# A change to a kernel

A Trainium2 kernel in raw Bass. Each change is traced through the code before it is run; then its result is given, and at the end why.

## The inputs

From the reference program:

~~~python
D_MODEL = 1024
BATCH = 1
SEQ = 256
DEPTH = 1
CHUNK = 64
N_MEM = 256
EPS = 1e-6
ROPE_THETA = 10000.0
RET_HEADS = 4
RET_DK = 64
RET_DV = 128
SWA_HEADS = 4
SWA_KV_HEADS = 2
SWA_DH = 64
SWA_WINDOW = 128
SWA_WIN_CHUNKS = SWA_WINDOW // CHUNK
MEM_HEADS = 4
MEM_DH = 64
N_EXPERTS = 32
TOP_K = 4
D_EXPERT = D_MODEL
SWIGLU_LIMIT = 7.0
SWIGLU_ALPHA = 1.702
MOE_BLOCK = 256
RET_QK_W = RET_HEADS * RET_DK
RET_V_W = RET_HEADS * RET_DV
SWA_Q_W = SWA_HEADS * SWA_DH
SWA_KV_W = SWA_KV_HEADS * SWA_DH
MEM_Q_W = MEM_HEADS * MEM_DH
MEM_KV_W = 2 * MEM_HEADS * MEM_DH
MIX_WIDTH = RET_V_W + SWA_Q_W + MEM_Q_W
IN_SPLITS = (RET_QK_W, RET_QK_W, RET_V_W, RET_V_W, SWA_Q_W, SWA_KV_W, SWA_KV_W, MEM_Q_W)
IN_WIDTH = RET_QK_W * 2 + RET_V_W * 2 + SWA_Q_W + SWA_KV_W * 2 + MEM_Q_W
kernel_name = "hybrid_retention_swa_memory_moe_block"
_drawn_inputs = setup_inputs
def setup_inputs(seed: int = 0) -> dict:
    key = jax.random.key(seed)
    ks = jax.random.split(key, 24)
    f32 = jnp.float32
    nrm = lambda k, shape, s: jax.random.normal(k, shape, f32) * s
    gain = lambda k, shape: 1.0 + 0.02 * jax.random.normal(k, shape, f32)
    x = jax.random.normal(ks[0], (BATCH, SEQ, D_MODEL), f32)
    mem = jax.random.normal(ks[1], (BATCH, N_MEM, D_MODEL), f32)
    offsets = jax.random.randint(ks[2], (BATCH, 1), 0, 64, dtype=jnp.int32) * CHUNK
    positions = (offsets + jnp.arange(SEQ, dtype=jnp.int32)[None, :]).astype(jnp.int32)
    return {
        "x": x,
        "mem": mem,
        "positions": positions,
        "g_mix": gain(ks[3], (DEPTH, D_MODEL)),
        "g_mem": gain(ks[4], (DEPTH, D_MODEL)),
        "w_in": nrm(ks[5], (DEPTH, D_MODEL, IN_WIDTH), D_MODEL ** -0.5),
        "w_mem_kv": nrm(ks[6], (DEPTH, D_MODEL, MEM_KV_W), D_MODEL ** -0.5),
        "swa_q_gain": gain(ks[7], (DEPTH, SWA_DH)),
        "swa_k_gain": gain(ks[8], (DEPTH, SWA_DH)),
        "swa_sinks": nrm(ks[9], (DEPTH, SWA_HEADS), 0.5),
        "mem_q_gain": gain(ks[10], (DEPTH, MEM_DH)),
        "mem_k_gain": gain(ks[11], (DEPTH, MEM_DH)),
        "w_out": nrm(ks[12], (DEPTH, MIX_WIDTH, D_MODEL), MIX_WIDTH ** -0.5),
        "g_ffn": gain(ks[13], (DEPTH, D_MODEL)),
        "w_router": nrm(ks[14], (DEPTH, D_MODEL, N_EXPERTS), D_MODEL ** -0.5),
        "b_router": nrm(ks[15], (DEPTH, N_EXPERTS), 0.01),
        "w_up": nrm(ks[16], (DEPTH, N_EXPERTS, D_MODEL, 2 * D_EXPERT), D_MODEL ** -0.5),
        "b_up": nrm(ks[17], (DEPTH, N_EXPERTS, 2 * D_EXPERT), 0.01),
        "w_down": nrm(ks[18], (DEPTH, N_EXPERTS, D_EXPERT, D_MODEL), D_EXPERT ** -0.5),
        "b_down": nrm(ks[19], (DEPTH, N_EXPERTS, D_MODEL), 0.01),
    }
def setup_inputs(seed=0):
    import zlib
    import numpy as np
    out = dict(_drawn_inputs(seed))
    spreads = {}
    factors = {'g_mem': 7.977,
     'swa_q_gain': 19.191,
     'swa_k_gain': 27.685,
     'swa_sinks': 8.0,
     'mem_q_gain': 6.196,
     'mem_k_gain': 5.577,
     'b_up': 36.727,
     'b_down': 42.49,
     'g_ffn': 4.505,
     'b_router': 7.242}
    for name, (base, spread) in spreads.items():
        noise = np.random.default_rng([zlib.crc32(name.encode()), seed]).standard_normal(out[name].shape)
        drawn = base * np.exp(spread * noise) if base else spread * noise
        out[name] = __import__('jax').numpy.asarray(drawn.astype(out[name].dtype))
    for name, factor in factors.items():
        out[name] = (out[name] * factor).astype(out[name].dtype)
    return out
~~~

## The kernel

This version passes the check below. Parts that the changes do not touch are left out, as marked.

~~~python
from contextlib import ExitStack
import numpy as np
import concourse.bass as bass
from concourse import mybir
P = 128
CHUNK = 64
EPS = 1e-6
ROPE_THETA = 10000.0
RET_HEADS, RET_DV = 4, 128
SWA_HEADS, SWA_KV_HEADS = 4, 2
MEM_HEADS = 4
DH = 64
# ... lines 13 to 19 left out
SLOTS = 64
RING = 12
# ... lines 22 to 35 left out
CONST_COLS = 0
# ... lines 37 to 39 left out
KEPT_CONSTS, EARLY_CONSTS = CONST_AT["row"][1], CONST_AT["before"][1]
# ... lines 41 to 46 left out
def shape_constants(n_experts):
# ... lines 48 to 68 left out
    pair = np.arange(18) % (n_experts // 2)
    put("row", p[:, None] % n_experts - 2.0 * pair[None, :])
    return c
def layer_kernel(nc, x, mem, x_turned, mem_turned, positions, w_mq, w_in, w_mem_kv, small_params, w_out_rows, w_router, w_moe, b_up,
                 b_down, constants, out):
    _, S, D = x.shape
    E = w_router.shape[2]
    F = b_up.shape[2] // 2
    TILES = S // P
    KD = D // P
    KF = F // P
    PAIRS = E // 2
    BLOCKS = S // SLOTS
    N = 512
# ... lines 83 to 86 left out
    H2_BANKS, H2_LAST = (2, 7, 5, 6), 3
    ROUTE_BANKS = (2, 5)
    FIRST_GATHER_BANKS, GATHER_BANKS = (6, 7), (1, 3)
    DOWN_BANKS, TURN_BANKS, BACK_BANK = (0, 2), (0, 1), 2
    RESULT_BANKS = (4, 5, 6, 7)
    assert (S, D, F, E) == (256, 1024, 1024, P // 4) and mem.shape[1] == S
    MIX_CHUNKS = 8
    UP_CHUNKS = KD
    DOWN_CHUNKS = KF // 2
    PAIR_CHUNKS = UP_CHUNKS + DOWN_CHUNKS
    TWOS = PAIR_CHUNKS // 2
# ... lines 98 to 102 left out
    with ExitStack() as ctx:
        def sb(name, shape, dt=F32):
            return ctx.enter_context(nc.sbuf_tensor(name, shape, dt))
        def sem(name):
            return ctx.enter_context(nc.semaphore(name))
        psum = ctx.enter_context(nc.psum_tensor("psum", [P, 8, N], F32))
# ... lines 109 to 126 left out
        xy = carve(TILES * D).rearrange("p (t d) -> p t d", t=TILES)
        const = carve(KEPT_CONSTS)
        bup_rows = carve(N)
        gatesT = tiles(carve(TILES * P))
# ... lines 131 to 133 left out
        rs_ffn = carve(TILES)
        sel_and_gated = carve(2 * TILES * P)
        sel, gated = (tiles(a) for a in (sel_and_gated[:, 0:TILES * P], sel_and_gated[:, TILES * P:]))
        back = tiles(carve(TILES * P))
        expert_start = at[0]
        XT_cols, actT_cols, Y, sig = carve(KD * P), carve(KF * P), carve(D), carve(N)
# ... lines 140 to 154 left out
        logits, chosen, spared, powers, spots = (tiles(router[:, i * TILES * E:(i + 1) * TILES * E]) for i in range(5))
        iota_one = router[:, TILES * E * 5:]
        ones, before, small, late_const = borrowed(Y, P, P, 224, CONST_COLS - EARLY_CONSTS)
# ... lines 158 to 189 left out
        slots = [ring[:, s, :] for s in range(RING)]
        two_slots = [ring[:, s:s + 2, :].rearrange("p s c -> p (s c)") for s in range(0, RING, 2)]
# ... lines 192 to 217 left out
        ident = constant("ident")
# ... lines 219 to 227 left out
        two_in = [sem(f"two_in{d}") for d in range(TWOS)]
        fifth_in, seventh_in, ninth_in, tenth_half_in = (
            sem("fifth_in"), sem("seventh_in"), sem("ninth_in"), sem("tenth_half_in"))
        quarters_in = [sem(f"quarter_in{i}") for i in range(4)]
        half_used = sem("half_used")
        slot_used = sem("slot_used")
# ... lines 234 to 257 left out
            sem("cat_mem"), sem("cat_swa"), sem("ret_gated"), sem("ret_turned"), sem("cat_ret"))
        x2_half, h2_half, h2T_half, xt_first = sem("x2_half"), sem("h2_half"), sem("h2T_half"), sem("xt_first")
        mixed, x2_ready = sem("mixed"), sem("x2_ready")
        h2_turned, h2T_ready, routed, top_ready, top_exp = (
            sem("h2_turned"), sem("h2T_ready"), sem("routed"), sem("top_ready"), sem("top_exp"))
# ... lines 263 to 268 stand in the diff
        sig_ready, act_ready = sem("sig_ready"), sem("act_ready")
        up_done = sem("up_done")
        up_read = sem("up_read")
        gatesT_ready, bdown_used = sem("gatesT_ready"), sem("bdown_used")
        gated_turned, back_ready = sem("gated_turned"), sem("back_ready")
        act_turned, actT_ready = sem("act_turned"), sem("actT_ready")
        down_half, y_ready, combined, y_added = sem("down_half"), sem("y_ready"), sem("combined"), sem("y_added")
        def pair_used(q):
            return q * PAIR_CHUNKS + (MIX_CHUNKS + PAIR_CHUNKS)
        block = ctx.enter_context(nc.Block())
        def overflowing(eng):
            eng.wait_ge(count_ready, 1)
            return eng.value_load(count_i[0:1, 0:1], min_val=0, max_val=S) > SLOTS
        def further_blocks(eng, pair):
            with eng.Fori(0, BLOCKS - 1) as b:
                with eng.Fori(0, PAIRS) as p:
                    pair(b * PAIRS + p, p)
# ... lines 286 to 288 left out
        def _(sp):
            for i, (k0, k1) in enumerate(zip(FIRST_PIECES, FIRST_PIECES[1:])):
                if i > 0:
                    sp.dma_start(hT_and_gains[:, x_piece(i)], x_turned[:, x_piece(i)]).then_inc(xT_in[i], 16)
                part = slice((KD - k1) * N, (KD - k0) * N)
                sp.dma_start(w_group[3][:, part], w_in[3, :, part]).then_inc(swa_w_in[i], 16)
            for t in range(TILES):
                sp.dma_start(xy[:, t], x[0, t * P:(t + 1) * P, :]).then_inc(x_in[t], 16)
            sp.dma_start(pos_i, positions).then_inc(pos_in, 16)
            sp.dma_start(param, small_params).then_inc(params_in, 16)
            sp.dma_start(slots[0][:, 0:2048], w_mq).then_inc(w_mq_in, 16)
# ... lines 300 to 304 left out
            sp.dma_start(before, constants[:, KEPT_CONSTS:EARLY_CONSTS]).then_inc(const_in, 16)
# ... lines 306 to 309 left out
            def two_chunks(idx):
                return w_moe[bass.ds(idx, 1)].rearrange("o r c -> (o r) c")
            def chunk(n):
                return w_moe[n // 2, :, n % 2 * SLOT_COLS:(n % 2 + 1) * SLOT_COLS]
            def first_chunk(j):
                sp.dma_start(slots[j], chunk(j)).then_inc(two_in[j // 2], 16)
# ... lines 316 to 337 left out
            sp.wait_ge(routed, TILES)
            first_chunk(11)
            def wait_used(q, j):
                sp.wait_ge(slot_used, q * PAIR_CHUNKS + (MIX_CHUNKS - PAIR_CHUNKS + j + 1))
            def credit(d):
                for arrived in ((), (), (fifth_in,), (seventh_in,), (ninth_in,), (tenth_half_in, *quarters_in))[d]:
                    sp.sem_inc(arrived, 16)
            def second_pair():
                for j in range(HALVED):
                    for i in range(2):
# ... lines 348 to 352 left out
                        sp.dma_start(slots[j][:, part], chunk(PAIR_CHUNKS + j)[:, part]).then_inc(two_in[j // 2], 16)
                for j in range(HALVED, SINGLES):
                    wait_used(1, j)
                    sp.dma_start(slots[j], chunk(PAIR_CHUNKS + j)).then_inc(two_in[j // 2], 16)
                for d in range(SINGLES // 2, TWOS):
                    wait_used(1, 2 * d + 1)
                    sp.dma_start(two_slots[d], two_chunks(TWOS + d)).then_inc(two_in[d], 16)
                for d in range(TWOS):
                    credit(d)
            def pair(q, p):
                for d in range(TWOS):
# ... lines 364 to 369 stand in the diff
                    wait_used(q, 2 * d + 1)
                    sp.dma_start(two_slots[d], two_chunks(q * TWOS + d)).then_inc(two_in[d], 16)
                for d, arrived in ((2, ((two_in[2],), (fifth_in,))), (3, ((two_in[3],), (seventh_in,))),
                                   (4, ((two_in[4],), (ninth_in,))), (5, ((two_in[5], tenth_half_in), quarters_in))):
                    for i in range(2):
                        wait_used(q, 2 * d + i)
                        src = chunk(q * PAIR_CHUNKS + 2 * d + i)
                        size = SLOT_COLS // len(arrived[i])
                        for k, done in enumerate(arrived[i]):
                            part = slice(k * size, (k + 1) * size)
                            sp.dma_start(slots[2 * d + i][:, part], src[:, part]).then_inc(done, 16)
            def store_result():
                for n in range(2):
                    for t in range(TILES):
                        sp.wait_ge(y_added, 2 * n + t + 1)
# ... lines 385 to 392 stand in the diff
                store_result()
            with sp.Else():
                store_result()
            sp.wait_ge(out_written, 16 * 4)
        @block.gpsimd
        def _(pool):
            count = [0]
            def step(ins):
                count[0] += 1
                ins.then_inc(pool_step, 1)
                pool.wait_ge(pool_step, count[0])
            nc.gpsimd.memset(ones, 1.0).then_inc(ones_ready, 1)
            step(nc.gpsimd.memset(minus_half, -0.5))
            def root(name, summed, done, ss, rs, width):
                n = ss.shape[1]
                pool.wait_ge(summed, done)
                step(nc.gpsimd.tensor_scalar(ss, ss, 1.0 / width, EPS, ALU.mult, ALU.add))
# ... lines 410 to 417 left out
            for t in range(TILES):
                pool.wait_ge(squares["ffn"], t + 1)
                step(nc.gpsimd.tensor_scalar(ss_half[:, t:t + 1], ss_half[:, t:t + 1], 1.0 / D, EPS, ALU.mult, ALU.add))
            for t in range(TILES):
                pool.wait_ge(squares["ffn"], t + 3)
                step(nc.gpsimd.tensor_scalar(ss_ffn[:, t:t + 1], ss_half[:, 2 + t:3 + t], 1.0 / D, ss_half[:, t:t + 1],
                                             ALU.mult, ALU.add))
                nc.gpsimd.tensor_tensor(rs_ffn[:, t:t + 1], ss_ffn[:, t:t + 1], minus_half[:, 0:1], ALU.pow
                                        ).then_inc(rstd["ffn"], 1)
        @block.scalar
        def _(act):
            act.dma_start(hT_and_gains[:, x_piece(0)], x_turned[:, x_piece(0)]).then_inc(xT_in[0], 16)
            def row_squares(name, src, ss, arrived, other):
                for t in range(TILES):
                    act.wait_ge(arrived[t], 16)
# ... lines 433 to 436 left out
            row_squares("x", xy, ss_x, x_in, tmpB)
# ... lines 438 to 483 left out
            for h in range(MEM_HEADS):
                act.wait_ge(mem_max_ready, h + 1)
                for t in range(TILES):
                    c = 2 * h + t
                    nc.scalar.activation(memP[:, h, t], psum[:, HEAD_BANKS[h], t * 256:(t + 1) * 256], ACT.Exp, scale=SCALE,
                                         bias=mem_neg[:, c:c + 1], accum_out=mem_sum[:, c:c + 1]).then_inc(mem_exp, 1)
# ... lines 490 to 496 left out
            for h in range(SWA_HEADS):
                act.wait_ge(swa_max_ready, h + 1)
                for t, (lo, hi) in enumerate(((0, P), (P, 3 * P))):
                    c = 2 * h + t
                    nc.scalar.activation(swaP[:, h, lo:hi], swaP[:, h, lo:hi], ACT.Exp, bias=swa_neg[:, c:c + 1],
                                         accum_out=swa_sum[:, c:c + 1]).then_inc(swa_exp, 1)
                    nc.scalar.activation(swa_sink[:, c:c + 1], parameter("sinks")[:, h:h + 1], ACT.Exp,
                                         bias=swa_neg[:, c:c + 1]).then_inc(swa_exp, 1)
# ... lines 505 to 509 left out
            for t in range(TILES):
                act.wait_ge(ret_read, t + 1)
                nc.scalar.activation(tmpA[:, t * N:(t + 1) * N], psum[:, RET_O_BANKS[t]], ACT.Square
# ... lines 513 to 519 left out
            for n in range(4):
                act.dma_start(bup_rows[n * E:(n + 1) * E, :], b_up[0, :, n * N:(n + 1) * N]).then_inc(bup_in, 16)
# ... lines 522 to 524 left out
            for t in range(TILES):
                act.wait_ge(ret_turned, t + 1)
                nc.scalar.activation(catT[:, 0:4, t * P:(t + 1) * P], psum[:, 5 + t].rearrange("p (h n) -> p h n", h=4),
                                     ACT.Copy).then_inc(cat_ret, 1)
            def square_half(c):
                n, t = c // 2, c % 2
# ... lines 531 to 537 stand in the diff
            square_half(1)
            for t in range(TILES):
                square_half(2 + t)
                act.wait_ge(top_ready, t + 1)
                nc.scalar.activation(powers[:, t], logits[:, t], ACT.Exp, bias=top_neg[:, t:t + 1])
                nc.scalar.activation(top_g[:, t], top_v[:, t, 0:TOP_K], ACT.Exp, bias=top_neg[:, t:t + 1],
                                     accum_out=top_sum[:, t:t + 1]).then_inc(top_exp, 1)
# ... lines 545 to 551 stand in the diff
                    if i == 0:
# ... lines 553 to 560 stand in the diff
                                         psum[:, TURN_BANKS[i]].rearrange("p (k s) -> p k s", k=4), ACT.Copy
                                         ).then_inc(actT_ready, 1)
# ... lines 563 to 575 stand in the diff
        @block.vector
        def _(dve):
            V = nc.vector
            count = [0]
            def step(ins):
                count[0] += 1
                ins.then_inc(dve_step, 1)
                dve.wait_ge(dve_step, count[0])
            def turned_gain(dst, src, gain0, k0, kn, n):
                g = norm_gain[:, gain0 + k0:gain0 + k0 + kn].unsqueeze(2).to_broadcast([P, kn, n])
                return V.tensor_tensor(dst, src.rearrange("p (k n) -> p k n", k=kn), g, ALU.mult)
            for i, k in enumerate(reversed(range(KD))):
                if i in FIRST_PIECES:
                    dve.wait_ge(xT_in[FIRST_PIECES.index(i)], 16)
                V.tensor_scalar(hT[:, k], hT[:, k], norm_gain[:, k:k + 1], None, ALU.mult).then_inc(hT_ready, 1)
            dve.wait_ge(pos_in, 16)
            dve.wait_ge(const_in, 16 * 3)
            step(V.tensor_copy(posf, pos_i))
            for t in range(TILES):
                step(V.tensor_scalar(angle[:, 0, t], constant("inv"), posf[:, t:t + 1], None, ALU.mult))
            step(V.tensor_scalar(turns[:, 0], angle[:, 0], float(1 / (2 * np.pi)), ROUND, ALU.mult, ALU.add))
            step(V.tensor_scalar(turns[:, 1], angle[:, 0], float(1 / (2 * np.pi)), 0.25, ALU.mult, ALU.add))
            step(V.tensor_scalar(turns[:, 1], turns[:, 1], ROUND, None, ALU.add))
            step(V.tensor_scalar(turns[:], turns[:], ROUND, None, ALU.subtract))
            step(V.tensor_copy(angle[:, 1], angle[:, 0]))
            for part in (TWO_PI_HI, TWO_PI_MID, TWO_PI_LO):
                step(V.scalar_tensor_tensor(out=angle[:, 0:2], in0=turns[:], scalar=-part, in1=angle[:, 0:2],
                                            op0=ALU.mult, op1=ALU.add))
            step(V.tensor_scalar(angle[:, 1], angle[:, 1], float(np.pi / 2), None, ALU.add))
# ... lines 605 to 608 left out
            V.tensor_scalar(sin2[:, :, 0:32], angle[:, 2], -1.0, None, ALU.mult)
# ... lines 610 to 612 left out
            step(V.tensor_copy(swa_gain[:, 4:6], parameter("swa_k").unsqueeze(1).to_broadcast([P, 2, DH])))
            dve.wait_ge(rstd["x"], 1)
            for t in range(TILES):
                V.tensor_scalar(cosr[:, t], cos2[:, t], rs_x[:, t:t + 1], None, ALU.mult)
                last = V.tensor_scalar(sinr[:, t], sin2[:, t], rs_x[:, t:t + 1], None, ALU.mult)
            last.then_inc(rotation_ready, 1)
# ... lines 619 to 624 left out
            def head_sums(name, src, ss, done, n):
                dve.wait_ge(squares[name], done)
                V.tensor_reduce(ss, heads(src, n), AX_X, ALU.add).then_inc(sums[name], 1)
# ... lines 628 to 643 left out
            def rotate(dst, src, swapped, cos, sin, n):
                src, dst, swapped = heads(src, n), heads(dst, n), heads(swapped, n)
                for lo, hi in ((0, 32), (32, 64)):
                    last = V.tensor_tensor(swapped[:, :, lo:hi], src[:, :, 32 - lo:64 - lo],
# ... lines 648 to 669 left out
            def gate(t):
                dve.wait_ge(rg_sig, t + 1)
                V.scalar_tensor_tensor(out=rg[:, t], in0=psum[:, 3 + t], scalar=rs_x[:, t:t + 1], in1=rg[:, t],
                                       op0=ALU.mult, op1=ALU.mult).then_inc(rg_ready, 1)
# ... lines 674 to 688 left out
            for h in range(SWA_HEADS):
# ... lines 690 to 695 left out
                V.tensor_scalar(swa_neg[:, 2 * h:2 * h + 2], swa_max[:, 2 * h:2 * h + 2],
                                parameter("sinks")[:, h:h + 1], -1.0, ALU.max, ALU.mult).then_inc(swa_max_ready, 1)
            dve.wait_ge(decay_ready, RET_HEADS)
            for h in range(RET_HEADS):
# ... lines 700 to 702 left out
                V.scalar_tensor_tensor(out=retP[:, h], in0=psum[:, RET_BANKS[h], 0:3 * P], scalar=SCALE,
                                       in1=decay[:, h], op0=ALU.mult, op1=ALU.mult).then_inc(retP_ready, 1)
            for h in range(SWA_HEADS):
# ... lines 706 to 708 left out
                step(V.reciprocal(swa_inv[:, 2 * h:2 * h + 2], swa_inv[:, 2 * h:2 * h + 2]))
                for t, (lo, hi) in enumerate(((0, P), (P, 3 * P))):
                    V.tensor_scalar(swaP[:, h, lo:hi], swaP[:, h, lo:hi], swa_inv[:, 2 * h + t:2 * h + t + 1], None,
                                    ALU.mult).then_inc(swaP_ready, 1)
            for t in range(TILES):
                head_sums("ret", tmpA[:, t * N:(t + 1) * N], ss_ret[:, 4 * t:4 * t + 4], t + 1, 4)
            for t in range(TILES):
                dve.wait_ge(rstd["ret"], t + 1)
                o = tmpB[:, t * N:(t + 1) * N]
                step(V.tensor_tensor(heads(o, 4), heads(psum[:, RET_O_BANKS[t]], 4),
                                     per_head(rs_ret[:, 4 * t:4 * t + 4], 4, RET_DV), ALU.mult))
                V.tensor_tensor(o, o, rg[:, t], ALU.mult).then_inc(ret_gated, 1)
            def add_mixed(c):
                n, t = c // 2, c % 2
                dve.wait_ge(mixed, c + 1)
                parts = ((0, N, x2_ready),) if c < 3 else ((0, N // 2, x2_half), (N // 2, N, x2_ready))
                for lo, hi, ready in parts:
                    part = xy[:, t, n * N + lo:n * N + hi]
                    V.tensor_tensor(part, psum[:, MIXED_BANKS[c], lo:hi], part, ALU.add).then_inc(ready, 1)
            def take_h2(c):
                i, t = c // 2, c % 2
                if c == 3:
# ... lines 731 to 734 left out
                    turned_gain(hT[:, 6:8, t * P:(t + 1) * P], psum[:, H2_LAST, 0:2 * P], 2 * KD, 6, 2, P
# ... lines 736 to 740 left out
            def choose(t):
                dve.wait_ge(routed, t + 1)
                dve.wait_ge(rstd["ffn"], t + 1)
                step(V.scalar_tensor_tensor(out=logits[:, t], in0=psum[:, ROUTE_BANKS[t], 0:E], scalar=rs_ffn[:, t:t + 1],
                                            in1=parameter("b_router"), op0=ALU.mult, op1=ALU.add))
                step(V.max(top_v[:, t], logits[:, t]))
                step(V.memset(top_v[:, t, TOP_K:], GONE))
                step(V.match_replace(spared[:, t], top_v[:, t], logits[:, t], -GONE))
                V.tensor_scalar(chosen[:, t], spared[:, t], -GONE, None, ALU.is_equal).then_inc(chosen_ready, 1)
                V.tensor_scalar(top_neg[:, t:t + 1], top_v[:, t, 0:1], -1.0, None, ALU.mult).then_inc(top_ready, 1)
            def weigh(t):
                dve.wait_ge(top_exp, t + 1)
                step(V.reciprocal(top_inv[:, t:t + 1], top_sum[:, t:t + 1]))
                V.scalar_tensor_tensor(out=gates[:, t], in0=powers[:, t], scalar=top_inv[:, t:t + 1], in1=chosen[:, t],
                                       op0=ALU.mult, op1=ALU.mult).then_inc(gates_ready, 1)
            def build_whose(p):
# ... lines 757 to 762 stand in the diff
            add_mixed(1)
            take_h2(0)
            take_h2(1)
# ... lines 766 to 784 stand in the diff
                        last = V.tensor_scalar(sel[:, t, e * SLOTS:(e + 1) * SLOTS], constant("iota"),
                                               place[:, t, bass.ds(2 * q + e, 1)], rs_ffn[:, t:t + 1],
                                               ALU.is_equal, ALU.mult)
                last.then_inc(sel_ready, 1)
            def build_gated(q, p):
                for t in range(TILES):
                    for e in range(2):
                        last = V.tensor_scalar(gated[:, t, e * SLOTS:(e + 1) * SLOTS], constant("iota"),
                                               place[:, t, bass.ds(2 * q + e, 1)], gates[:, t, bass.ds(2 * p + e, 1)],
                                               ALU.is_equal, ALU.mult)
                last.then_inc(gated_ready, 1)
            def take_gathered(q, i, banks=GATHER_BANKS):
                dve.wait_ge(gathered, 2 * q + (i + 1))
                turned_gain(XT[:, 4 * i:4 * i + 4], psum[:, banks[i]], 2 * KD, 4 * i, 4, P).then_inc(xt_ready, 1)
            for b in range(BLOCKS):
                last = V.tensor_scalar(place[:, :, b * E:(b + 1) * E], spots, -1.0 - b * SLOTS, None, ALU.add)
            step(last)
            weigh(1)
            dve.wait_ge(gathered, 1)
            turned_gain(XT[:, 0:2], psum[:, 6, 0:2 * P], 2 * KD, 0, 2, P).then_inc(xt_first, 1)
            turned_gain(XT[:, 2:4], psum[:, 6, 2 * P:4 * P], 2 * KD, 2, 2, P).then_inc(xt_ready, 1)
            dve.wait_ge(counted, 1)
            step(V.tensor_reduce(count_f, psum[:, 4, 256:256 + E], AX_X, ALU.max))
            V.tensor_copy(count_i, count_f[0:1]).then_inc(count_ready, 1)
            take_gathered(0, 1, FIRST_GATHER_BANKS)
            def pair(q, p, first=False):
                if not first:
                    for i in range(2):
                        take_gathered(q, i)
                build_sel(q + 1)
                if not first:
                    dve.wait_ge(back_ready, q)
                build_gated(q, p)
                for i in range(2):
                    dve.wait_ge(up_done, 4 * q + (2 * i + 1))
                    V.tensor_scalar(glu, psum[:, i], LIMIT, None, ALU.min).then_inc(glu_ready, 1)
                    dve.wait_ge(up_done, 4 * q + (2 * i + 2))
                    V.tensor_scalar(lin, psum[:, 2 + i], LIMIT, -LIMIT, ALU.min, ALU.max).then_inc(up_read, 1)
                    dve.wait_ge(up_read, 2 * q + (i + 1))
                    V.scalar_tensor_tensor(out=lin, in0=lin, scalar=1.0, in1=glu, op0=ALU.add, op1=ALU.mult
                                           ).then_inc(lin1_ready, 1)
                    dve.wait_ge(lin1_ready, 2 * q + (i + 1))
                    dve.wait_ge(sig_ready, 2 * q + (i + 1))
                    V.tensor_tensor(sig, lin, sig, ALU.mult).then_inc(act_ready, 1)
                    if i == 0:
                        dve.wait_ge(act_ready, 2 * q + 1)
                        dve.wait_ge(biased, q + 1)
                        build_whose(p + 1)
            def add_result(done):
                for c in range(4):
                    n, t = c // 2, c % 2
                    dve.wait_ge(combined, done - 3 + c)
                    part = xy[:, t, n * N:(n + 1) * N]
                    V.tensor_tensor(part, psum[:, RESULT_BANKS[c]], part, ALU.add).then_inc(y_added, 1)
# ... lines 839 to 847 left out
        def _(pe):
# ... lines 849 to 874 left out
            def project(n, t, b, done, steps=range(KD), used=0):
# ... lines 876 to 881 left out
                if k == KD - 1:
                    mm.then_inc(done, 1)
# ... lines 884 to 887 left out
            def turn_heads(src, b, groups, done):
# ... lines 889 to 892 left out
                mm.then_inc(done, 1)
# ... lines 894 to 973 left out
            for g in range(2):
                pe.wait_ge(swaPT_ready, 2 * g + 2)
                for c, (t, b) in enumerate(((0, 0), (1, 0), (1, 1))):
                    for r in range(2):
                        h = 2 * g + r
                        first = g * 256 + t * P
                        mm = pe.matmul(psum[r * DH:(r + 1) * DH, 4, first:first + P], sv[:, b, g * DH:(g + 1) * DH],
                                       swaPT[:, h, c * P:(c + 1) * P], start=b == 0, stop=b == t)
            mm.then_inc(swa_read, 1)
            def mix(c, steps):
                n, t = c // 2, c % 2
                for i in steps:
                    k = (6, 7, 4, 5, 0, 1, 2, 3)[i]
                    if i == 4 and n == 0:
                        pe.wait_ge(cat_ret, t + 1)
                    mm = pe.matmul(psum[:, MIXED_BANKS[c]], catT[:, k, t * P:(t + 1) * P],
                                   w_out_sb[n][:, k], start=i == 0, stop=i == KD - 1)
                if i == KD - 1:
                    mm.then_inc(mixed, 1)
            def turn_h2(c):
# ... lines 994 to 998 left out
                for k in range(4):
                    first = (4 * i + k) * P
                    bank, col = (H2_LAST, k - 2) if c == 3 and k >= 2 else (H2_BANKS[c], k)
                    if c == 3 and k == 2:
                        pe.wait_ge(x2_ready, c + 1)
                    mm = turn(psum[:, bank, col * P:(col + 1) * P], xy[:, t, first:first + P])
                    if k == 0 and c in (1, 3):
                        mm.then_inc(slot_used, 1)
# ... lines 1007 to 1024 stand in the diff
            pe.wait_ge(cat_mem, 1)
            mix(0, range(2))
            for t in range(TILES):
                pe.wait_ge(ret_gated, t + 1)
                for h in range(RET_HEADS):
                    c = t * N + h * P
# ... lines 1031 to 1034 left out
            mix(0, range(2, 8))
            mix(1, range(8))
            pe.wait_ge(w_out_in[1], 16)
            turn_h2(0)
            mix(2, range(2))
            turn_h2(1)
            mix(2, range(2, 8))
            mix(3, range(2))
# ... lines 1043 to 1052 stand in the diff
                    mm = pe.matmul(psum[:, n], whose[rows, :], bup_rows[rows, :], start=start, stop=False,
                                   skip_group_check=True)
                return mm
            def gather(q, ks=range(KD), banks=GATHER_BANKS):
                pe.wait_ge(sel_ready, q + 1)
                for k in ks:
                    c = (k % 4) * P
                    for t in range(TILES):
                        mm = pe.matmul(psum[:, banks[k // 4], c:c + P], xy[:, t, k * P:(k + 1) * P], sel[:, t],
# ... lines 1062 to 1077 stand in the diff
                pe.wait_ge(count_ready, 1)
                pe.wait_ge(gates_ready, TILES)
# ... lines 1080 to 1100 stand in the diff
                    mm = turn(psum[:, TURN_BANKS[i], k * P:(k + 1) * P], sig[:, k * P:(k + 1) * P])
                mm.then_inc(act_turned, 1)
            def wait_chunk(q, j, first):
                if first:
                    if j % 2 == 0:
                        pe.wait_ge(two_in[j // 2], 32)
                    return
                arrived = (*(two_in[j // 2] if j % 2 == 0 else None for j in range(5)), fifth_in, two_in[3], seventh_in,
# ... lines 1109 to 1132 stand in the diff
                        bias(p, (1, 3)).then_inc(biased, 1)
                    elif j == half + 2:
                        pe.wait_ge(gated_ready, q + 1)
                        pe.wait_ge(up_read, 2 * q + 1)
                        turn(psum[:, BACK_BANK, 0:P], gated[:, 0])
                        turn(psum[:, BACK_BANK, P:2 * P], gated[:, 1]).then_inc(gated_turned, 1)
                    elif j == UP_CHUNKS - 1:
                        turn_act(q, 0)
                    wait_chunk(q, j, first)
                    weights = [slots[j][:, k * 2 * F:(k + 1) * 2 * F] for k in range(2)]
                    last = j % half == half - 1
                    for i in range(2):
                        k = 2 * (j % half) + i
                        for part in range(2):
                            bank = j // half + 2 * part
                            for e in range(2):
                                r = e * SLOTS
                                column = e * 2 * N + part * N
                                mm = pe.matmul(psum[r:r + SLOTS, bank], XT[:, k, r:r + SLOTS],
                                               weights[i][:, column:column + N], start=k == 0 and not first,
                                               stop=k == KD - 1, skip_group_check=True)
                                if j == half and i + part + e == 0:
                                    mm.then_inc(slot_used, 1)
                            if last and i == 1:
# ... lines 1157 to 1167 stand in the diff
                    last = i == DOWN_CHUNKS - 1
                    slot = slots[UP_CHUNKS + i]
                    wait_chunk(q, UP_CHUNKS + i, first)
                    for k in range(2):
                        if not first and i == DOWN_CHUNKS - 2 and k == 1:
                            pe.wait_ge(tenth_half_in, q * 16)
                        for n in range(2):
                            if not first and last:
                                pe.wait_ge(quarters_in[2 * k + n], q * 16)
                            for e in range(2):
                                r = e * SLOTS
                                column = ((2 * k + n) * 2 + e) * N
                                mm = pe.matmul(psum[r:r + SLOTS, DOWN_BANKS[n]], actT[:, 2 * i + k, r:r + SLOTS],
                                               slot[:, column:column + N],
                                               start=i == 0 and k == 0, stop=last and k == 1)
                                if i + k + n + e == 0:
                                    mm.then_inc(slot_used, 1)
# ... lines 1185 to 1197 stand in the diff
                further_blocks(pe, lambda r, p: pair(r + PAIRS, p, own=True))
def by_rows(w):
    k, n = w.shape[0] // P, w.shape[1]
    return w.reshape(k, P, n).transpose(1, 0, 2).reshape(P, k * n)
def up_chunks(w):
# ... lines 1203 to 1242 left out
~~~

## The check

Each version is built for the chip and then run in the instruction-level simulator with its race detector on. The run must end, and the outputs must be finite and agree with the reference within bounds. A version can fail by a data race, a semaphore race, a deadlock, NaN or inf, wrong values, a read of memory that it has not written, or a refusal by the build. The simulator fills memory that was never written with NaN and refuses most reads of bytes that still belong to an earlier tile.

## Change 1, to the kernel above

~~~diff
--- before.py
+++ after.py
@@ -263,6 +263,7 @@
         chosen_ready, gates_ready, placed, count_ready = (
             sem("chosen_ready"), sem("gates_ready"), sem("placed"), sem("count_ready"))
         gates_turned, counted = sem("gates_turned"), sem("counted")
+        sel_first = sem("sel_first")
         sel_ready, gated_ready, whose_ready = sem("sel_ready"), sem("gated_ready"), sem("whose_ready")
         biased, gathered, xt_ready = sem("biased"), sem("gathered"), sem("xt_ready")
         glu_ready, lin1_ready = sem("glu_ready"), sem("lin1_ready")
@@ -364,6 +365,17 @@
                     wait_used(q, 2 * d + 1)
                     sp.dma_start(two_slots[d], two_chunks(p * TWOS + d)).then_inc(two_in[d], 16)
                     credit(d)
+            def pair_before_last():
+                q = PAIRS - 2
+                for d in range(TWOS - 1):
+                    wait_used(q, 2 * d + 1)
+                    sp.dma_start(two_slots[d], two_chunks(q * TWOS + d)).then_inc(two_in[d], 16)
+                    credit(d)
+                for j, done in ((PAIR_CHUNKS - 2, two_in[TWOS - 1]), (PAIR_CHUNKS - 1, quarters_in[0])):
+                    wait_used(q, j)
+                    sp.dma_start(slots[j], chunk(q * PAIR_CHUNKS + j)).then_inc(done, 16)
+                for arrived in (tenth_half_in, *quarters_in[1:]):
+                    sp.sem_inc(arrived, 16)
             def last_pair():
                 q = PAIRS - 1
                 for d in range(2):
@@ -385,8 +397,9 @@
                         sp.dma_start(out[0, t * P:(t + 1) * P, n * N:(n + 1) * N], xy[:, t, n * N:(n + 1) * N]
                                      ).then_inc(out_written, 16)
             second_pair()
-            with sp.Fori(2, PAIRS - 1) as q:
+            with sp.Fori(2, PAIRS - 2) as q:
                 pair(q, q)
+            pair_before_last()
             last_pair()
             with sp.If(overflowing(sp)):
                 further_blocks(sp, lambda r, p: pair(r + PAIRS, p))
@@ -531,7 +544,7 @@
                 act.wait_ge(x2_ready, c + 1)
                 if n == 1:
                     act.wait_ge(squares["ffn"], t + 1)
-                spare = (sig, sel_and_gated)[t]
+                spare = XT_cols[:, t * N:(t + 1) * N]
                 nc.scalar.activation(spare, xy[:, t, n * N:(n + 1) * N], ACT.Square, accum_out=ss_half[:, c:c + 1]
                                      ).then_inc(squares["ffn"], 1)
             square_half(0)
@@ -545,7 +558,7 @@
             act.wait_ge(gates_turned, 1)
             nc.scalar.activation(gatesT[0:E], psum[0:E, 4, 0:256].rearrange("p (t n) -> p t n", t=TILES), ACT.Copy
                                  ).then_inc(gatesT_ready, 1)
-            def pair(q, first=False):
+            def pair(q, bdown=False):
                 for i in range(2):
                     act.wait_ge(glu_ready, 2 * q + (i + 1))
                     nc.scalar.activation(sig, glu, ACT.Sigmoid, scale=ALPHA).then_inc(sig_ready, 1)
@@ -553,8 +566,8 @@
                         act.wait_ge(gated_turned, q + 1)
                         nc.scalar.activation(back, psum[:, BACK_BANK, 0:256].rearrange("p (t n) -> p t n", t=TILES), ACT.Copy
                                              ).then_inc(back_ready, 1)
-                    elif first:
-                        act.wait_ge(act_ready, 2)
+                    elif bdown:
+                        act.wait_ge(act_ready, 2 * q + 2)
                         act.dma_start(Y[0:E, :], b_down[0]).then_inc(bdown_in, 16)
                     act.wait_ge(act_turned, 2 * q + (i + 1))
                     nc.scalar.activation(actT[:, 4 * i:4 * i + 4],
@@ -563,13 +576,14 @@
                 for n in range(2):
                     if n == 0:
                         act.wait_ge(down_half, q + 1)
-                        if first:
+                        if bdown:
                             act.wait_ge(bdown_used, 1)
                     else:
                         act.wait_ge(slot_used, pair_used(q))
                     nc.scalar.activation(Y[:, n * N:(n + 1) * N], psum[:, DOWN_BANKS[n]], ACT.Copy).then_inc(y_ready, 1)
-            pair(0, first=True)
-            with act.Fori(1, PAIRS) as q:
+            pair(0)
+            pair(1, bdown=True)
+            with act.Fori(2, PAIRS) as q:
                 pair(q)
             with act.If(overflowing(act)):
                 further_blocks(act, lambda r, p: pair(r + PAIRS))
@@ -757,6 +771,14 @@
                 V.tensor_scalar(whose.rearrange("p (e s) -> p e s", e=2),
                                 constant("half").unsqueeze(2).to_broadcast([P, 2, SLOTS]), constant("row")[:, bass.ds(p, 1)], None,
                                 ALU.is_equal).then_inc(whose_ready, 1)
+            def place_and_select(t):
+                dve.wait_ge(placed, t + 1)
+                step(V.scalar_tensor_tensor(out=spots[:, t], in0=psum[:, ROUTE_BANKS[t], 64:64 + E], scalar=1.0,
+                                            in1=chosen[:, t], op0=ALU.add, op1=ALU.mult))
+                for e in range(2):
+                    last = V.tensor_scalar(sel[:, t, e * SLOTS:(e + 1) * SLOTS], iota_one, spots[:, t, e:e + 1],
+                                           rs_ffn[:, t:t + 1], ALU.is_equal, ALU.mult)
+                last.then_inc((sel_first, sel_ready)[t], 1)
             V.tensor_scalar(iota_one, constant("iota"), 1.0, None, ALU.add)
             build_whose(0)
             add_mixed(0)
@@ -766,19 +788,13 @@
             add_mixed(2)
             take_h2(2)
             choose(0)
+            place_and_select(0)
             add_mixed(3)
             take_h2(3)
             weigh(0)
             V.memset(place[:, :, BLOCKS * E:], -FAR)
             choose(1)
-            dve.wait_ge(placed, 1)
-            step(V.scalar_tensor_tensor(out=spots, in0=psum[:, 5, 64:128].rearrange("p (t e) -> p t e", t=TILES),
-                                        scalar=1.0, in1=chosen, op0=ALU.add, op1=ALU.mult))
-            for t in range(TILES):
-                for e in range(2):
-                    last = V.tensor_scalar(sel[:, t, e * SLOTS:(e + 1) * SLOTS], iota_one, spots[:, t, e:e + 1],
-                                           rs_ffn[:, t:t + 1], ALU.is_equal, ALU.mult)
-            last.then_inc(sel_ready, 1)
+            place_and_select(1)
             def build_sel(q):
                 for t in range(TILES):
                     for e in range(2):
@@ -1007,18 +1023,23 @@
                     elif c == 3 and k == 1:
                         mm.then_inc(h2_half, 1)
                 mm.then_inc(h2_turned, 1)
-            def route(t):
-                for k in range(KD):
+            def route(t, steps=range(KD)):
+                for k in steps:
                     if t == 1 and k == 4:
                         pe.wait_ge(h2T_half, 1)
                     elif k % 4 == 0 or (t == 1 and k == 6):
                         pe.wait_ge(h2T_ready, 2 * (k // 4) + t + 1)
                     mm = pe.matmul(psum[:, ROUTE_BANKS[t], 0:E], hT[:, k, t * P:(t + 1) * P], wr[:, k],
                                    start=k == 0, stop=k == KD - 1)
-                mm.then_inc(routed, 1)
-            def keep_warm(n, bank):
-                for _ in range(n):
-                    pe.matmul(psum[:, bank, 0:P], ident, ones, start=True, stop=True)
+                if k == KD - 1:
+                    mm.then_inc(routed, 1)
+            def count(t):
+                pe.wait_ge(chosen_ready, t + 1)
+                here = psum[:, ROUTE_BANKS[t], 64:64 + E]
+                mm = pe.matmul(here, before, chosen[:, t], start=True, stop=t == 0)
+                if t == 1:
+                    mm = pe.matmul(here, ones, chosen[:, 0], start=False, stop=True)
+                mm.then_inc(placed, 1)
             pe.wait_ge(ones_ready, 1)
             pe.wait_ge(swaPT_ready, 4)
             pe.wait_ge(w_out_in[0], 16)
@@ -1043,10 +1064,12 @@
             turn_h2(2)
             mix(3, range(2, 5))
             route(0)
-            mix(3, range(5, 8))
-            keep_warm(3, H2_LAST)
+            mix(3, range(5, 7))
+            count(0)
+            mix(3, range(7, 8))
+            route(1, range(2))
             turn_h2(3)
-            route(1)
+            route(1, range(2, KD))
             def bias(p, banks, start=False):
                 for n in banks:
                     rows = slice(n * E, (n + 1) * E)
@@ -1062,16 +1085,20 @@
                                        start=t == 0, stop=t == TILES - 1)
                     if k % 4 == 3:
                         mm.then_inc(gathered, 1)
+            def gather_first(t, ks):
+                pe.wait_ge((sel_first, sel_ready)[t], 1)
+                for k in ks:
+                    c = (k % 4) * P
+                    mm = pe.matmul(psum[:, FIRST_GATHER_BANKS[k // 4], c:c + P], xy[:, t, k * P:(k + 1) * P], sel[:, t],
+                                   start=t == 0, stop=t == 1, skip_group_check=True)
+                if t == 1:
+                    mm.then_inc(gathered, 1)
+            gather_first(0, range(KD // 2))
+            count(1)
             pe.wait_ge(bup_in, 16 * 4)
             pe.wait_ge(whose_ready, 1)
-            bias(0, (0, 1), start=True)
-            keep_warm(3, H2_LAST)
-            pe.wait_ge(chosen_ready, 2)
-            pe.matmul(psum[:, 5, 64:128], before, chosen.rearrange("p t e -> p (t e)"), start=True, stop=False)
-            pe.matmul(psum[:, 5, 96:128], ones, chosen[:, 0], start=False, stop=True).then_inc(placed, 1)
-            bias(0, (2, 3), start=True).then_inc(biased, 1)
-            keep_warm(4, 7)
-            gather(0, range(KD // 2), FIRST_GATHER_BANKS)
+            bias(0, (0, 2), start=True)
+            gather_first(1, range(KD // 2))
             pe.matmul(psum[:, 4, 256:256 + E], ones, chosen[:, 0], start=True, stop=False)
             pe.matmul(psum[:, 4, 256:256 + E], ones, chosen[:, 1], start=False, stop=True).then_inc(counted, 1)
             def turn_gates():
@@ -1080,21 +1107,22 @@
                 for t in range(TILES):
                     mm = turn(psum[0:E, 4, t * P:(t + 1) * P], gates[:, t])
                 mm.then_inc(gates_turned, 1)
-            def combine(q):
+            def combine(q, cs=range(4), start=False):
                 pe.wait_ge(back_ready, q + 1)
-                for c in range(4):
+                for c in cs:
                     n, t = c // 2, c % 2
                     pe.wait_ge(y_ready, 2 * q + (n + 1))
-                    pe.matmul(psum[:, RESULT_BANKS[c]], back[:, t], Y[:, n * N:(n + 1) * N], start=False, stop=False,
+                    pe.matmul(psum[:, RESULT_BANKS[c]], back[:, t], Y[:, n * N:(n + 1) * N], start=start, stop=False,
                               skip_group_check=True).then_inc(combined, 1)
-            def combine_bdown():
+            def combine_bdown(cs):
                 pe.wait_ge(gatesT_ready, 1)
                 pe.wait_ge(bdown_in, 16)
-                for c in range(4):
+                for c in cs:
                     n, t = c // 2, c % 2
-                    mm = pe.matmul(psum[:, RESULT_BANKS[c]], gatesT[0:E, t], Y[0:E, n * N:(n + 1) * N], start=True, stop=False,
+                    mm = pe.matmul(psum[:, RESULT_BANKS[c]], gatesT[0:E, t], Y[0:E, n * N:(n + 1) * N], start=False, stop=False,
                                    skip_group_check=True)
-                mm.then_inc(bdown_used, 1)
+                if c == 3:
+                    mm.then_inc(bdown_used, 1)
             def turn_act(q, i):
                 pe.wait_ge(act_ready, 2 * q + (i + 1))
                 for k in range(4):
@@ -1109,24 +1137,30 @@
                            two_in[4], ninth_in, two_in[5], None)[j]
                 if arrived is not None:
                     pe.wait_ge(arrived, q * 16 + 16 * (TWO_LOADS[j // 2] - 1 if j % 2 == 0 else 0))
-            def pair(q, p, first=False, own=False):
-                if not first:
-                    pe.wait_ge(up_read, 2 * q)
-                    gather(q)
-                    if not own:
-                        combine(q - 1)
+            def pair(q, p, first=False, second=False, own=False):
                 half = UP_CHUNKS // 2
                 for j in range(UP_CHUNKS):
                     if first and j == 0:
                         pe.wait_ge(xt_first, 1)
-                    elif j == first:
+                    elif not first and j == 0:
+                        pe.wait_ge(up_read, 2 * q)
+                        gather(q, range(KD // 2))
+                        if not own:
+                            combine(q - 1, (0,), start=second)
                         pe.wait_ge(xt_ready, 2 * q + 1)
-                    elif j == half // 2:
+                    elif first and j == 1:
+                        pe.wait_ge(xt_ready, 1)
+                    elif j == 1:
+                        gather(q, range(KD // 2, KD))
+                        if not own:
+                            combine(q - 1, (1,), start=second)
+                    elif j == 2:
+                        if not first and not own:
+                            combine(q - 1, (2, 3), start=second)
                         pe.wait_ge(xt_ready, 2 * q + 2)
-                    if first and j == 1:
-                        gather(0, range(KD // 2, KD), FIRST_GATHER_BANKS)
-                        turn_gates()
-                    if j == half - 1 and not first:
+                    if j == half - 1 and first:
+                        bias(0, (1, 3), start=True).then_inc(biased, 1)
+                    elif j == half - 1:
                         pe.wait_ge(whose_ready, q + 1)
                         bias(p, (0, 2))
                     elif j == half + 1 and not first:
@@ -1157,11 +1191,15 @@
                                 mm.then_inc(up_done, 1)
                         if first and i == 0 and j < HALVED:
                             mm.then_inc(half_used, 1)
+                        if first and i == 0 and j == 1:
+                            gather_first(0, range(KD // 2, KD))
+                            gather_first(1, range(KD // 2, KD))
+                            turn_gates()
                     if not last:
                         mm.then_inc(slot_used, 1)
                 pe.wait_ge(back_ready, q + 1)
                 for i in range(DOWN_CHUNKS):
-                    if i == 2:
+                    if i == 1:
                         turn_act(q, 1)
                     if i % 2 == 0:
                         pe.wait_ge(actT_ready, 2 * q + (i // 2 + 1))
@@ -1185,13 +1223,14 @@
                             if last and k == 1 and n == 0:
                                 mm.then_inc(down_half, 1)
                     mm.then_inc(slot_used, 1)
-                if first:
-                    combine_bdown()
+                    if second and i >= 2:
+                        combine_bdown((0, 1) if i == 2 else (2, 3))
                 if own:
                     combine(q)
             pair(0, 0, first=True)
+            pair(1, 1, second=True)
             overflow = overflowing(pe)
-            with pe.Fori(1, PAIRS) as q:
+            with pe.Fori(2, PAIRS) as q:
                 pair(q, q)
             combine(PAIRS - 1)
             with pe.If(overflow):
~~~

### Trace

1. The hunks in order.
   - New semaphore `sel_first`.
   - SP: `pair_before_last`, using `two_in`, `quarters_in`, `tenth_half_in`; the loop now ends at PAIRS-2.
   - ACT: square scratch moves to `XT_cols`; the `b_down` load into `Y` moves from pair 0 to pair 1.
   - DVE: `place_and_select(t)` replaces the joint placement, with banks 2 and 5, `spots`, `sel`.
   - PE: `route` gets steps, `count(t)` replaces the joint count, `keep_warm` goes.
   - PE: `gather_first` into banks 6 and 7; the first bias is split into (0,2) and (1,3).
   - PE: `combine` and `combine_bdown` take bank lists and new start flags; `gather` is split over j=0 and j=1; `turn_act(q,1)` moves to i==1; pair 1 is peeled.

2. SP supply. The loop runs q=2..13, then q=14 specially, then 15. At q=14, d=0..4 load and credit. Chunk 10 arrives on `two_in[5]`, chunk 11 on `quarters_in[0]`, and `tenth_half_in` and quarters 1..3 are credited 16. Does PE read chunk 11 before it lands? The first wait of i=3 is `quarters_in[0]`, k=0 n=0, before any use of that slot, and the whole chunk is behind it. Each semaphore still grows by 16 for that pair, and the credits follow `wait_used(q, 11)`, past PE's earlier waits. Closed.

3. Square scratch. `XT_cols` has 1024 columns; t=0 takes 0:512 and t=1 takes 512:1024. `square_half(2+t)` overwrites its own earlier scratch behind `squares["ffn"], t + 1`. DVE's first XT write follows `choose(1)`, whose `rstd["ffn"], 2` stands behind all four squares through Pool. Which older data share `XT_cols` is in left-out lines; nothing printed shows a live one.

4. Routing and counting. `route(0)` ends before `count(0)`. Does `count(0)`, start=True in bank 2 columns 64:96, disturb the logits? It waits `chosen_ready` 1; `choose(0)` has then read the logits behind a `step`. That chain needs `routed` 1 and squares up to 3, which need only `mixed` 3, already signalled. DVE waits `placed` 1 before `add_mixed(3)`, while PE issues `count(0)` before the last step of `mix(3)`, so there is no cycle. `route(1, range(2))` opens bank 5, last read by `take_h2(2)`; `route(0)` at k=4 already waited `h2T_ready` 3. `turn_h2(3)` between writes banks 6 and 3, so bank 5's partial sum survives. `count(1)` waits `chosen_ready` 2. `sel` reads `spots` behind a `step`.

5. Bank reuse before pair 0. `gather_first(0, range(4))` writes bank 6, which `take_h2(3)` read; `route(1, range(2, KD))` waited `h2T_half` and `h2T_ready` 4 first. `bias(0, (0, 2), start=True)` writes bank 2, and `sel_first` 1 proves the placement read of bank 2 finished. No conflict here.

6. The first gather's accumulation. Its call order is now
   `gather_first(0, range(KD // 2))`, `count(1)`, the bias, `gather_first(1, range(KD // 2))`, with `start=t == 0, stop=t == 1, skip_group_check=True`. For t=0:
   - k=0: start=True, bank 6 columns 0:128.
   - k=1: start=True, columns 128:256.
   - k=2: start=True, columns 256:384.
   - k=3: start=True, columns 384:512.

   Does the t=0 sum survive until t=1 adds? The removed call went through `gather`, which has t inside k, so each column group closed before the next start. The Trainium skill's PSUM page states that a starting matmul clears the written-bits of the entire 2 KiB bank on the quadrants it writes, without clearing data, and that a later matmul without the flag overwrites where the bit is clear.

   All four outputs cover 128 partitions, hence all four quadrants. After k=3 only columns 384:512 keep set bits. Then for t=1, start=False: k=0 finds clear bits in 0:128 and overwrites; k=1 and k=2 likewise in 128:384. Only k=3 adds. Setting bits in 0:128 does not restore the lost t=0 data.

7. Does anything between restore the bits? `count(1)` writes bank 5 and the bias writes banks 0 and 2. Neither touches bank 6. The second half in pair 0 at j==1 repeats the pattern in bank 7: k=4..7 start in t=0, then t=1 overwrites k=4,5,6 and adds k=7. `skip_group_check=True` only lifts the group check; the bits act as issued.

8. Effect. For experts 0 and 1, slots holding a token from rows 0..127 get zero in hidden chunks 0,1,2,4,5,6, since `sel[:, 1]` has zero columns for those slots; tokens of the second tile are right. So XT for pair 0 lacks 768 of 1024 features for the affected tokens. With top 4 of 32 experts over 256 tokens, experts 0 and 1 receive first-tile tokens in any ordinary draw, and their gated outputs enter `out`. All numbers stay finite.

9. `b_down` into `Y`, pair 1. ACT waits `act_ready` 4, which needs `up_done` 8, after PE's `combine(0, ...)` at j=0..2. PE's `combine_bdown` at i=2 and 3 waits `bdown_in`; the load was issued before ACT's `act_turned` 4 wait. `bdown_used` follows c=3, before ACT rewrites `Y`. Ordered.

10. Result banks. `combine(0, ..., start=True)` puts one full-width start in each of 4..7, so later adds hold. Bank 4's readers finished: `back_ready` 1 follows the gates copy on ACT, and `turn_gates` waited `count_ready`. Banks 6 and 7 have been read once `xt_ready` reaches 2.

11. Split gather and early turn. At j=1 bank 3 is free by `up_read` 2q; `gathered` still grows by two per pair. `turn_act(q, 1)` at i==1 waits `act_ready` 2q+2, after DVE read bank 1, and writes bank 1 while the down sums use 0 and 2. In pair 0, `bias(0, (1, 3), start=True)` at j=3 precedes the second half's matmuls at j=4.

12. Forecast. The waits traced hold, and no deadlock or race follows from printed lines. The certain fault on any schedule is the interleaved starts in banks 6 and 7, losing the first tile's share of six of eight chunks for pair 0. The expected failure is finite wrong values.

Verdict before the run: it gives wrong values (chance of passing: 9 in 100).

### Result

The version failed with a data race.

~~~text
PsumBankConflict: PSUM bank conflict (core 0): PE WRITE(psum) and the earlier Activation READ(psum) both use PSUM bank 2, partitions 0-31, and nothing orders them: the earlier instruction is Activation instruction #96 and engine PE is only synchronized with Activation instructions through #95.
Prior Instruction I-590 : ACT Activation wait:S[slot_used]>=20 out=[dt.float32@everything_set+55986:[[57048, 128], [1, 512]]] in=[dt.float32@psum_set+1024:[[4096, 128], [1, 512]], 0, 1, 0] func=ActivationFunctionType.Copy  update:S[y_ready]++1
Current Instruction I-1915 :  PE Matmult out=[dt.float32@psum_set+1024:[[4096, 64], [1, 512]]] in=[dt.float32@everything_set+512:[[57048, 128], [1, 512]], dt.float32@everything_set+53426:[[57048, 128], [1, 64]]] start_tensor_calc=True stop_tensor_calc=False tile_size=(128, 64) tile_position=(0, 0) 
~~~

## Trying a fix

PE I-1915 writes bank 2 from XT and the second part of slot 0: pair 1's first up matmul with `part` 1. ACT I-590 may still read that bank, copying down sums to `Y` behind `slot_used` 20, which is `pair_used(0)`. The old `combine(q - 1)` waited `y_ready` 2q before any up matmul. Now `combine(q - 1, (0,), start=second)` waits only 2q-1, the bank 0 copy; 2q comes at j=2. PE must have `y_ready` 2q before j=0 reaches bank 2; waiting after the first combine keeps the split. Step 6's fault is also real: four starts per bank in `gather_first` clear the bits of earlier columns, so t=1 overwrites three of four. One start per bank, at k 0 and 4, leaves the other columns clear for t=0 and set for t=1.

~~~diff
--- before.py
+++ after.py
@@ -1091,5 +1091,5 @@
                     c = (k % 4) * P
                     mm = pe.matmul(psum[:, FIRST_GATHER_BANKS[k // 4], c:c + P], xy[:, t, k * P:(k + 1) * P], sel[:, t],
-                                   start=t == 0, stop=t == 1, skip_group_check=True)
+                                   start=t == 0 and k % 4 == 0, stop=t == 1, skip_group_check=True)
                 if t == 1:
                     mm.then_inc(gathered, 1)
@@ -1148,4 +1148,5 @@
                         if not own:
                             combine(q - 1, (0,), start=second)
+                            pe.wait_ge(y_ready, 2 * q)
                         pe.wait_ge(xt_ready, 2 * q + 1)
                     elif first and j == 1:
~~~

`y_ready` 2q orders both `Y` copies of pair q-1 before the up matmuls; its increment needs only `slot_used` from the finished pair, so no cycle forms. Blocks with `own=True` already waited inside `combine(q)`. The single start per gather bank keeps all first-tile sums, and no other matmul enters banks 6 or 7 between the halves. Remaining risk lies in later pairs that this run never reached: the peeled `b_down` load, the supply of pair 14, and left-out lines. Chance of passing: 85 in 100.

The patched version passed the check.

The run bears out the patch as a whole; it was not run on a chip. Both edits cure, but no run tested the `start` edit alone. What is given up is overlap: the part 0 matmuls of j=0 and the second half-gather now also follow the bank 2 copy. That I-1915 reads XT and slot 0 guesses at left-out layout. "needs only `slot_used`" holds for the n=1 copy's own wait but leaves out the copy ahead of it: ACT's n=0 copy first waits `down_half`, in pair 1 also `bdown_used`. PE signals these in the finished pair too, so they close no cycle.

## Why change 1 failed

Two engines in one PSUM bank and quadrant must be ordered, whichever bytes they touch; the rule comes from the message and the Trainium skill's PSUM page. Before the change, `combine(q - 1)` ran all four c ahead of the up matmuls, and its c=2 wait on `y_ready` 2q also guarded bank 2. That page says an overlap raises `PSUM_COLLISION` and mostly gives the reader wrong data, so the fault can show on a chip too.

The trace in hindsight. What step 11 says holds, but it leaves out the fault. It checked the split gather with "bank 3 is free by `up_read` 2q" and never asked who last read banks 0 and 2, which the j=0 up matmuls open. Step 12's "no deadlock or race follows from printed lines" is false. The moved `combine` was treated as arithmetic only, not as a carrier of `y_ready` waits. The lines `DOWN_BANKS, TURN_BANKS, BACK_BANK = (0, 2), (0, 1), 2`, the ACT copy loop and the wait in `combine` show the gap.

Step 6 is sound on the printed code. The race stopped the first run, so no run showed these wrong values. The patched version does not have the fault: `start=t == 0 and k % 4 == 0` clears the bits of each bank once.

To carry over. When a call is split or delayed, list the semaphore waits inside it and check which later reads and writes by the same engine, in PSUM or SBUF, relied on them. Do so for everything the engine touches between the old place and the new one.
